# A change to a kernel

A Trainium2 kernel in raw Bass. Each change is traced through the code before it is run; then its result is given, and at the end why.

## The inputs

From the reference program:

~~~python
D_MODEL = 1024
BATCH = 1
SEQ = 512
DEPTH = 1
DN_HEADS = 4
DN_HEAD_DIM = 128
DN_WIDTH = DN_HEADS * DN_HEAD_DIM
CONV_WIDTH = 4
CHUNK = 64
SWA_HEADS = 8
SWA_KV_HEADS = 2
SWA_GROUP = SWA_HEADS // SWA_KV_HEADS
SWA_HEAD_DIM = 64
SWA_WIDTH = SWA_HEADS * SWA_HEAD_DIM
SWA_KV_WIDTH = SWA_KV_HEADS * SWA_HEAD_DIM
WINDOW = 128
MIX_WIDTH = DN_WIDTH + SWA_WIDTH
IN_SIZES = (3 * DN_WIDTH, DN_WIDTH, DN_HEADS, DN_HEADS, SWA_WIDTH, SWA_KV_WIDTH, SWA_KV_WIDTH)
IN_COLS = sum(IN_SIZES)
N_EXPERTS = 32
TOP_K = 4
D_FF = D_MODEL
SWIGLU_ALPHA = 1.702
SWIGLU_LIMIT = 7.0
MOE_BLOCK = 128
EPS = 1e-6
NEG = -1e30
DEPTH_2 = 2
GRID_W = 64
CTX_LEN = 256
Q_BLOCK = 128
ROPE_BASE = 10000.0
NEG_INF = -1e30
MLA_HEADS = 8
MLA_NOPE = 64
MLA_ROPE = 32
MLA_V = 64
MLA_Q_RANK = 256
MLA_KV_RANK = 256
GQA_HEADS = 8
GQA_KV_HEADS = 2
GQA_DIM = 64
WIN_HEADS = 8
WIN_KV_HEADS = 2
WIN_DIM = 64
CONV_CH = 512
CONV_K = 3
AB_MIX = MLA_HEADS * MLA_V + GQA_HEADS * GQA_DIM
AB_IN = sum(AB_SPLIT)
def setup_inputs(seed=0):
    out = dict(first_inputs(seed))
    for name, value in second_inputs(seed + 1).items():
        if name != "x":
            out[name + "_2"] = value
    return out
def setup_inputs(seed=0):
    import zlib
    import numpy as np
    out = dict(_drawn_inputs(seed))
    spreads = {}
    factors = {'norm1_w': 3.921,
     'dn_norm_w': 4.838,
     'q_norm_w': 8.0,
     'k_norm_w': 8.0,
     'sinks': 120.196,
     'b_router': 3.209,
     'b_up': 23.116,
     'b_down': 28.417,
     'mla_cq_gain_2': 8.0,
     'mla_ckv_gain_2': 3.037,
     'mla_q_gain_2': 8.0,
     'mla_k_gain_2': 8.0,
     'gqa_q_gain_2': 8.0,
     'gqa_k_gain_2': 8.0,
     'win_q_gain_2': 8.0,
     'win_k_gain_2': 8.0,
     'win_sink_2': 8.0,
     'norm2_w': 3.029}
    for name, (base, spread) in spreads.items():
        noise = np.random.default_rng([zlib.crc32(name.encode()), seed]).standard_normal(out[name].shape)
        drawn = base * np.exp(spread * noise) if base else spread * noise
        out[name] = jnp.asarray(drawn.astype(out[name].dtype))
    for name, factor in factors.items():
        out[name] = (out[name] * factor).astype(out[name].dtype)
    return out
~~~

## The kernel

This version passes the check below. Parts that the changes do not touch are left out, as marked.

~~~python
import numpy as np
import concourse.bass as bass
from concourse import mybir
from concourse.alu_op_type import AluOpType as ALU
from contextlib import ExitStack
F32 = mybir.dt.float32
I32 = mybir.dt.int32
U32 = mybir.dt.uint32
BF16 = mybir.dt.bfloat16
ACT = mybir.ActivationFunctionType
AX = mybir.AxisListType
EPS = 1e-6
# ... lines 13 to 27 left out
    def up(self, k=1):
        self.n += k
        return self.sem, k
    def now(self):
        return self.sem, self.n
    def at(self, n):
        return self.sem, self.base + n
    def here(self):
        self.base = self.n
def constants():
# ... lines 38 to 41 left out
    c0 = np.concatenate([eye, np.ones((128, 128))], 1)
    m1 = same & (p <= j)
    m2 = same & (p > j)
    cols = [m2, m1, same]
# ... lines 46 to 76 left out
def emit(nc, D, out, ctx):
# ... lines 78 to 85 left out
    mem = ctx.enter_context(nc.sbuf_tensor("mem", [128, WORDS], F32))
    PP = [ctx.enter_context(nc.psum_tensor(f"ps{i}", [128, 1024], F32)) for i in range(4)]
    PS = [PP[b // 2][:, (b % 2) * 512:(b % 2) * 512 + 512] for b in range(8)]
    top = [0]
    def alloc(*dims, dt=F32, at=None):
        n = int(np.prod(dims))
        if at is None:
            at = top[0]
            top[0] += n
        assert at + n <= WORDS, (at, n)
        v = mem[:, at:at + n]
        if dt != F32:
            v = v.bitcast(dt)
        if len(dims) == 2:
            v = v.rearrange("p (a b) -> p a b", b=dims[1])
        if len(dims) == 3:
            v = v.rearrange("p (a b c) -> p a b c", b=dims[1], c=dims[2])
        return v
    cst0 = alloc(256)
    ident, ones = cst0[:, 0:128], cst0[:, 128:256]
# ... lines 106 to 120 left out
    base = top[0]
# ... lines 122 to 131 left out
    done, bank, read = {}, {}, {}
# ... lines 133 to 136 left out
    def signal(name):
        if name not in signals:
            signals[name] = count(name)
        return signals[name]
# ... lines 141 to 162 left out
    def next_bank(e, key):
        turn[0] = (turn[0] + 1) % len(order)
        return fill(e, order[turn[0]], key)
    def emptied(key):
        c, n = read[key]
        return c.sem, n
    def empties(key):
        return read[key][0].up()
# ... lines 171 to 174 left out
    def transposes(e, items):
        for o, i in items:
            k = i.shape[0]
            r = e.transpose(o, i, ident[0:k, 0:k])
# ... lines 179 to 312 left out
        at = wide_at + (s - NSLOT) * 4096 if s < NSLOT_X - 1 else wide_at - 4096
        return mem[:, at:at + 4096] if s >= NSLOT else ring[:, s * 4096:(s + 1) * 4096]
    used, landed, before, taken, issued = {}, {}, {}, [0], [0]
# ... lines 316 to 318 left out
        before[n] = held.get(slot_of(n), -1)
# ... lines 320 to 358 left out
    top[0] = WORDS - 8192 - 5120 - 128
# ... lines 360 to 375 left out
    def pe_modulation(e):
# ... lines 377 to 388 left out
        for j in range(4):
            i = e.matmul(columns[:, :, j], modrow[:, j * 128:j * 128 + 128], ident[:, 0:128:32], start=True, stop=True)
# ... lines 391 to 400 left out
    def dve_modulation(e):
# ... lines 402 to 404 left out
        e.tensor_copy(cvec, cact[:, 0, :].unsqueeze(2).to_broadcast([128, 8, 32])).then_inc(*signal("cvec_spread").up())
# ... lines 406 to 417 left out
        e.tensor_scalar(xst[:, 0:4], xst[:, 0:4], 1.0 / 1024, EPS, ALU.mult, ALU.add).then_inc(*dve.up())
        done["x_mean"] = dve.now()
        e.wait_ge(*signal("root").at(1))
        e.reciprocal(xst[:, 0:4], xst[:, 0:4]).then_inc(*dve.up())
# ... lines 422 to 429 left out
    def act_modulation(e):
# ... lines 431 to 454 left out
        e.activation(xst[:, 0:4], xst[:, 0:4], ACT.Sqrt).then_inc(*signal("root").up())
# ... lines 456 to 479 left out
    top[0] = base
    MIX = alloc(8, 512)
    mark = top[0]
    alloc(10, 128)
    QKV = alloc(12, 512)
    ZT = alloc(4, 512)
    gsm = alloc(8, 16)
    g16, bet, eg, kd, bE, ngm = [gsm[:, i, :] for i in range(6)]
    sub = top[0]
    U = alloc(2, 515)
    swq = alloc(4, 512)
    swk = alloc(2, 512)
    swv = alloc(4, 128)
    BG = alloc(4, 8)
# ... lines 494 to 503 stand in the diff
    zero = alloc(128, at=WORDS - 4096 - 128)
    dmb = dma_count("mod_bias")
    dms = [dma_count(f"mod_row{i}") for i in range(2)]
    dz = dma_count("zero")
    def row_parts(r, j0, j1, bias, dst):
        chunks = lambda a: a.rearrange("(a n) -> a n", n=512)
        return slice(32 * j0 + r, 32 * (j1 - 1) + r + 1, 32), chunks(bias), chunks(dst)
    groups = [(0, [row_parts(0, 0, 4, D["b_ada"][0, 2048 * g:2048 * g + 2048], MOD[2048 * g:2048 * g + 2048])]) for g in range(1, 3)]
    for places in ([(0, 4, 0, 0)], [(0, 2, 0, 2048), (2, 4, 1, 0)], [(0, 4, 1, 1024)]):
        groups.append((1, [row_parts(r, j0, j1, D["mod_b_2"][l, c0:c0 + 512 * (j1 - j0)], MOD2[l][r, c0:c0 + 512 * (j1 - j0)])
                           for j0, j1, l, c0 in places for r in range(2)]))
    rows_stored = lambda n: 16 * sum(len(groups[q][1]) for q in range(n % 2, n + 1, 2))
    biases_in = lambda n: 16 * sum(len(groups[q][1]) for q in range(n + 1))
    def load_mod_biases(e, n):
        for rows, bias, dst in groups[n][1]:
            e.dma_start(mbias[rows, :], bias).then_inc(*dmb.up(16))
    M2, M1, BD = c1[:, 0, :], c1[:, 1, :], c1[:, 2, :]
    dk1 = dma_count("cst1b")
    gv, bv = [v.rearrange("p (a b) -> p a b", b=4) for v in (g16, bet)]
    sw_x = lambda i: swq[:, i, :] if i < 4 else swk[:, i - 4, :]
# ... lines 524 to 529 stand in the diff
            for n in range(16):
                if n % 4 == 0:
                    m, w = take()
                    w = x512(w)
                    e.wait_ge(*landed[m])
                o = next_bank(e, ("dn", n))
                products(e, o, [(w[:, k, n % 4 * 128:n % 4 * 128 + 128], H1[:, k, :]) for k in range(8)]).then_inc(*pe.up())
                done["dn", n] = pe.now()
                if n % 4 == 3:
                    used[m] = pe.now()
# ... lines 540 to 553 stand in the diff
                lo = max(n - 1, 0) * 128
                N = (n + 1) * 128 - lo
                o = next_bank(e, ("sw_s", h, n))
                e.matmul(o[:, 0:N], swq[p0:p0 + 64, h // 2, n * 128:n * 128 + 128], swk[p0:p0 + 64, kv, lo:lo + N],
                         start=True, stop=True).then_inc(*pe.up())
                done["sw_s", h, n] = pe.now()
        def turn_probs(h):
            e.wait_ge(*probs.at(h + 1))
            for n in range(4):
                o = next_bank(e, ("sw_t", h, n))
                transposes(e, [(o[:, k * 128:k * 128 + 128], lg_of(h)[:, n, k * 128:k * 128 + 128])
                               for k in ((0, 1) if n else (1,))]).then_inc(*pe.up())
                done["sw_t", h, n] = pe.now()
        def values(h):
            p0, kv = 64 * (h % 2), h // 4
            o = next_bank(e, ("sw_v", h))
            e.wait_ge(*emptied(("sw_t", h, 3)))
            for kt in (0, 2, 1, 3):
                N = 256 if kt < 3 else 128
                i = e.matmul(o[p0:p0 + 64, kt * 128:kt * 128 + N], swv[:, kt, kv * 64:kv * 64 + 64], pt_of(h)[:, kt, 0:N],
                             start=(kt == 0), stop=(kt == 3))
            i.then_inc(*pe.up())
            done["sw_v", h] = pe.now()
        m, w = take()
        w = x512(w)
        e.wait_ge(*landed[m])
        e.wait_ge(*d1.at(16))
        for i in range(4):
            o = next_bank(e, ("sw_x", i))
            products(e, o, [(w[:, k, i * 128:i * 128 + 128], H1[:, k, :]) for k in range(8)]).then_inc(*pe.up())
# ... lines 584 to 589 stand in the diff
        e.wait_ge(*landed[m])
        for i in range(4, 6):
            o = next_bank(e, ("sw_x", i))
            n0 = 8 + (i - 4) * 128
# ... lines 594 to 599 stand in the diff
            products(e, o[:, 8:136], [(H1[:, k, i * 128:i * 128 + 128], w[:, k, 264:392]) for k in range(8)]).then_inc(*pe.up())
# ... lines 601 to 615 stand in the diff
                scores(h + 1)
            next(filler, None)
            turn_probs(h)
            next(filler, None)
            values(h)
# ... lines 621 to 628 stand in the diff
                    u, y = n % 2, QKV[:, n, :]
                    e.wait_ge(*emptied(("dn", n)))
                    for j in range(4):
                        cw = VF[:, r_cw + j * 12 + n:r_cw + j * 12 + n + 1]
                        uv = U[:, u, j:j + 512]
                        if j == 0:
                            e.tensor_scalar(y, uv, cw, None, ALU.mult).then_inc(*dve.up())
                        else:
                            e.wait_ge(*dve.now())
                            e.scalar_tensor_tensor(y, uv, cw, y, ALU.mult, ALU.add).then_inc(*dve.up())
                    done["conv", n] = dve.now()
# ... lines 640 to 664 stand in the diff
                e.wait_ge(*dbo.at(48))
            for a in range(3):
                e.tensor_copy(BH[0:NEXP, a, :], BI[0:NEXP, :]).then_inc(*dve.up())
                if a < 2:
                    e.wait_ge(*dve.now())
                    e.tensor_tensor(BI[0:NEXP, :], BI[0:NEXP, :], BH[0:NEXP, a, :], ALU.subtract).then_inc(*dve.up())
                    e.wait_ge(*dve.now())
            done["biases", half] = dve.now()
        def scores(h):
            lg, m = lg_of(h), sm[:, h % 2, :]
            sk = sinkr[:, h:h + 1]
            for n in range(4):
                N = 256 if n else 128
                e.wait_ge(*done["sw_s", h, n])
# ... lines 679 to 687 left out
            e.tensor_scalar(m[:, 0:4], m[:, 0:4], sk, -1.0, ALU.max, ALU.mult).then_inc(*dve.up())
            done["sw_max", h] = dve.now()
            e.wait_ge(*signal("sw_exp").at(h + 1))
            e.tensor_tensor(m[:, 12:16], m[:, 4:8], m[:, 8:12], ALU.add).then_inc(*dve.up())
            e.wait_ge(*dve.now())
            e.reciprocal(m[:, 16:20], m[:, 12:16]).then_inc(*dve.up())
            e.wait_ge(*dve.now())
            for n in range(4):
                kl = slice(0 if n else 128, 256)
                i = e.tensor_scalar(lg[:, n, kl], lg[:, n, kl], m[:, 16 + n:17 + n], None, ALU.mult)
            i.then_inc(*signal("sw_probs").up())
        split_biases(0)
        for i in range(4):
            if i % 2 == 0:
# ... lines 702 to 719 stand in the diff
        g.then_inc(*dve.up())
        done["gate_sum"] = dve.now()
        e.wait_ge(*signal("gate_exp").at(1))
        e.tensor_scalar(ngm, ngm, 1.0, None, ALU.add).then_inc(*dve.up())
        done["gate_one"] = dve.now()
        e.wait_ge(*signal("gate_ln").at(1))
        e.scalar_tensor_tensor(g16, g16, 0.0, ngm, ALU.max, ALU.add).then_inc(*dve.up())
        e.wait_ge(*dve.now())
        e.tensor_scalar(g16, g16, -1.0, None, ALU.mult).then_inc(*dve.up())
        e.wait_ge(*dve.now())
        for i in range(4):
            g = e.tensor_tensor(gv[:, i, :], gv[:, i, :], rows4[:, 8:12], ALU.mult)
# ... lines 732 to 737 stand in the diff
        e.wait_ge(*dk1.at(16))
        e.wait_ge(*signal("neg_set").at(2))
        scores(0)
        e.wait_ge(*dbo.at(96))
        for h in range(8):
            p0 = 64 * (h % 2)
            if h < 7:
                scores(h + 1)
            next(filler, None)
            next(filler, None)
            e.wait_ge(*done["sw_v", h])
            e.tensor_copy(MIX[p0:p0 + 64, 4 + h // 2, :], bank["sw_v", h][p0:p0 + 64, :]).then_inc(*empties(("sw_v", h)))
# ... lines 750 to 756 stand in the diff
                if n >= 12:
                    e.activation(ZT[:, n - 12, :], bank["dn", n], ACT.Silu).then_inc(*empties(("dn", n)))
                else:
# ... lines 760 to 766 stand in the diff
                    e.wait_ge(*done["conv", n])
                    e.activation(QKV[:, n, :], QKV[:, n, :], ACT.Silu).then_inc(*act.up())
# ... lines 769 to 777 stand in the diff
                e.wait_ge(*done["sw_x", i])
                e.activation(sw_x(i), bank["sw_x", i], ACT.Copy).then_inc(*empties(("sw_x", i)))
            e.wait_ge(*emptied(("sw_x", i)))
            if i >= 2:
                e.wait_ge(*done["sw_sum", i - 2])
# ... lines 783 to 789 stand in the diff
            for n in range(4):
                kl = slice(0 if n else 128, 256)
                e.activation(lg[:, n, kl], lg[:, n, kl], ACT.Exp, bias=m[:, n:n + 1], accum_out=m[:, 4 + n:5 + n])
            e.activation(m[:, 8:12], m[:, 0:4], ACT.Exp, bias=sinkr[:, h:h + 1]).then_inc(*signal("sw_exp").up())
        for i in range(4):
            sw_square(i)
            if i:
                sw_root(i - 1)
        for i in range(4, 6):
            sw_square(i)
            sw_root(i - 1)
        sw_root(5)
        e.wait_ge(*emptied(("abv", 3)))
        e.activation(bv, BG[:, :, 4:8], ACT.Sigmoid).then_inc(*act.up())
# ... lines 804 to 832 left out
    def pool_mixer(e):
# ... lines 834 to 836 left out
        e.memset(mbias, 0.0).then_inc(*pool.up())
        e.tensor_copy(cvec[:, 0], cact[:, 0, :].unsqueeze(2).to_broadcast([128, 8, 32])).then_inc(*pool.up())
        for r in range(2):
            e.tensor_copy(cvec[:, 1, :, r:32:2], cact[:, 1 + r, :].unsqueeze(2).to_broadcast([128, 8, 16])).then_inc(*pool.up())
        done["cvec"] = pool.now()
        e.wait_ge(*done["cvec"])
        load_mod_biases(e, 0)
        e.memset(U[:, :, 0:3], 0.0).then_inc(*signal("u_zero").up())
        e.wait_ge(*done["biases", 0])
        for c, n in ((0, 0), (1024, 512), (2048, 1024)):
            e.dma_start(BIASD[:, :, c:c + 512], BH[0:NEXP, :, n:n + 512]).then_inc(*dbo.up(16))
        e.wait_ge(*dbo.now())
        e.dma_start(BI[0:NEXP, 0:512], D["b_up"][0, :, 1536:2048]).then_inc(*dbj.up(16))
        e.dma_start(BI[0:NEXP, 512:1536], D["b_down"][0]).then_inc(*dbj.up(16))
# ... lines 851 to 859 stand in the diff
    pool_mixer(nc.gpsimd)
    load_on(nc.sync, n_exp + NSLOT)
    meet()
    next_stage()
    def mod_steps():
        for n in range(len(groups)):
            for q in range(4):
                for k in range(2):
                    yield n, q, k
    def pe_mods(e):
        e.wait_ge(*done["cvec"])
        for n, q, k in mod_steps():
            if q == 0 and k == 0:
                o = fill(e, 2, ("om", n))
# ... lines 874 to 905 left out
    top[0] = sub
# ... lines 907 to 910 left out
    chunk_at = top[0]
# ... lines 912 to 916 left out
    assert top[0] <= mods_at
    units_of = lambda hp: [(a * 4 + i, 2 * hp + a, i) for a in range(2) for i in range(4)]
    tok = lambda i: slice(i * 128, i * 128 + 128)
    uv = lambda h, i: MIX[:, h, tok(i)]
    wt = lambda h, i: KB[:, h * 4 + i, :]
    dk = lambda h, i: QKV[:, 4 + h, tok(i)]
    aq = lambda h, i: QKV[:, 8 + h, tok(i)]
# ... lines 924 to 927 left out
        def at(place):
            p = places.index(place)
            if scan and (p < 7 or p % 4):
                steps(scan)
            steps(mods, at_places.get(place, 0))
# ... lines 933 to 937 left out
    def pe_chunks(e, hp, at):
        at("begin")
        for n, h, i in units_of(hp):
            gm = GM[:, n % 4, :]
            o = next_bank(e, ("gd", hp, n))
# ... lines 943 to 950 left out
        def turn_l(n):
            o = next_bank(e, ("lt", hp, n))
# ... lines 953 to 955 left out
        for n, h, i in units_of(hp):
            kT, qT = QKV[:, 4 + h, tok(i)], QKV[:, h, tok(i)]
            o = next_bank(e, ("vk", hp, n))
            transposes(e, [(o[:, 0:128], QKV[:, 8 + h, tok(i)]), (o[:, 128:256], kT)]).then_inc(*pe.up())
            done["vk", hp, n] = pe.now()
            o = next_bank(e, ("kk", hp, n))
# ... lines 962 to 970 left out
        for lv in range(1, 6):
            for n in range(8):
                o = next_bank(e, ("x1", hp, lv, n))
# ... lines 974 to 982 left out
            for n in range(8):
                o = next_bank(e, ("x2", hp, lv, n))
# ... lines 985 to 993 left out
        for n, h, i in units_of(hp):
            e.wait_ge(*emptied(("x2", hp, 5, n)))
            o = next_bank(e, ("u", hp, n))
            e.matmul(o[:, 0:128], XX[:, n, 128:256], uv(h, i), start=True, stop=True).then_inc(*pe.up())
            done["u", hp, n] = pe.now()
            o = next_bank(e, ("w", hp, n))
# ... lines 1000 to 1007 left out
    def dve_chunks(e, hp, at):
# ... lines 1009 to 1022 left out
        for n, h, i in units:
# ... lines 1024 to 1032 left out
            if n % 4 == 3:
                xl, zl = XX[:, n - 3:n + 1, 0:128], ZZ[:, n - 3:n + 1, :]
                e.wait_ge(*done["l", hp, n])
                e.tensor_tensor(xl, zl, c1[:, 9, :].unsqueeze(1).to_broadcast([128, 4, 128]), ALU.mult).then_inc(*dve.up())
                e.wait_ge(*dve.now())
                e.tensor_tensor(xl, ident.unsqueeze(1).to_broadcast([128, 4, 128]), xl, ALU.subtract).then_inc(*signal("x_left").up())
            if n % 2:
                at(f"k{n}")
        for lv in range(1, 6):
# ... lines 1042 to 1046 left out
            if lv < 5:
                for n, h, i in units[2 * lv - 2:2 * lv]:
                    q = e.tensor_tensor(QKV[:, h, tok(i)], QKV[:, h, tok(i)], EE[:, n, 256:384], ALU.mult)
                q.then_inc(*dve.up())
                done["q", hp] = dve.now()
            for n in range(8):
                e.wait_ge(*done["x2", hp, lv, n])
                x = slice(0 if lv < 5 else 128, 256)
# ... lines 1055 to 1099 left out
    def pool_chunks(e, hp, at):
# ... lines 1101 to 1104 left out
        for n, h, i in units_of(hp):
            if n >= 4 or hp:
                e.wait_ge(*(done["gd", hp, n - 4] if n >= 4 else done["x1", hp - 1, 5, n + 4]))
            e.tensor_scalar(GM[:, n % 4, 128:256], ones, g16[:, i * 4 + h:i * 4 + h + 1], None, ALU.mult).then_inc(*signal("gm_g").up())
            if n % 4 == 3:
                at(f"g{n}")
        for n in range(8):
# ... lines 1112 to 1114 left out
            e.tensor_tensor(XX[:, n, 128:256], ident, XX[:, n, 128:256], ALU.subtract).then_inc(*signal("x_right").up())
# ... lines 1116 to 1126 left out
    def pe_scan(e, hp):
# ... lines 1128 to 1130 left out
        for i in range(8):
            n_, hf = i // 2, 64 * (i % 2)
            hs = slice(hf, hf + 64)
# ... lines 1134 to 1144 left out
            for a in range(2):
# ... lines 1146 to 1149 left out
                pairs = ([(sb, QKV[:, h, i * 64:i * 64 + 64])] if i else []) + [(vn[hs, :], aq(h, n_)[hs, hs])]
# ... lines 1151 to 1155 left out
        o = next_bank(e, ("o_sum", hp))
        for a in range(2):
            e.wait_ge(*signal("o_squared").at(2 * hp + a + 1))
            for k in range(4):
                m = e.matmul(o[:, 4 * a + k:4 * a + k + 1], osq(hp)[:, a, tok(k)], ones[:, 0:1], start=True, stop=True)
# ... lines 1161 to 1166 left out
        for a in range(2):
            o = next_bank(e, ("o_scale", hp, a))
            for k in range(4):
                m = e.matmul(o[:, tok(k)], orn[:, hp, 4 * a + k:4 * a + k + 1].to_broadcast([128, 128]), ident, start=True, stop=True)
# ... lines 1171 to 1173 left out
    def dve_scan(e, hp):
        ws = lambda a: PS[a][:, 0:128]
        ko = lambda a: PS[a][:, 128:256]
        for i in range(8):
            n_, hf = i // 2, 64 * (i % 2)
            hs = slice(hf, hf + 64)
# ... lines 1180 to 1199 left out
        for a in range(2):
            e.wait_ge(*emptied(("o", hp, 7)))
            e.scalar_tensor_tensor(MIX[:, 2 * hp + a, :], QKV[:, 2 * hp + a, :], VF[:, r_dn:r_dn + 1], ZT[:, 2 * hp + a, :],
# ... lines 1203 to 1207 left out
        e.tensor_scalar(r, bank["o_sum", hp][:, 0:8], 1.0 / 128, EPS, ALU.mult, ALU.add).then_inc(*empties(("o_sum", hp)))
        yield
        yield
        e.wait_ge(*signal("root").at(hp + 1))
        e.reciprocal(r, r).then_inc(*signal("o_scale").up())
# ... lines 1213 to 1220 left out
    def act_scan(e, hp):
        for i in range(8):
            yield
            e.wait_ge(*done["o", hp, i, 1])
            e.activation(QKV[:, 2 * hp:2 * hp + 2, i * 64:i * 64 + 64], bank["o", hp, i][:, 0:128].rearrange("p (a n) -> p a n", n=64),
                         ACT.Copy).then_inc(*empties(("o", hp, i)))
            yield
        for a in range(2):
            e.wait_ge(*emptied(("o", hp, 7)))
            e.activation(osq(hp)[:, a, :], QKV[:, 2 * hp + a, :], ACT.Square).then_inc(*signal("o_squared").up())
# ... lines 1231 to 1233 left out
        e.activation(orn[:, hp, :], orn[:, hp, :], ACT.Sqrt).then_inc(*signal("root").up())
# ... lines 1235 to 1247 left out
    def pe_out1_begin(e):
# ... lines 1249 to 1252 left out
        for i, b in enumerate((3, 4, 5, 7)):
            o = fill(e, b, ("out1", 0, i))
            for ks in ((4, 5, 6), (7, 0, 1)):
                products(e, o, [(MIX[:, k, tok(i)], x512(w)[:, k, :]) for k in ks], start=(ks[0] == 4), stop=False)
                yield
    X = alloc(4, 1024, at=WORDS - 4096)
    top[0] = chunk_at
# ... lines 1260 to 1264 left out
    out1_at = top[0]
# ... lines 1266 to 1290 left out
    for j in range(NXB):
        nc.sync.dma_start(YD[(NMAIN + j) * 128:(NMAIN + j + 1) * 128, :].rearrange("p (a n) -> p a n", n=128),
                          zero.unsqueeze(1).to_broadcast([128, 8, 128])).then_inc(*dz.up(16))
# ... lines 1294 to 1311 left out
    top[0] = mark
# ... lines 1313 to 1316 left out
    assert top[0] <= chunk_at
    top[0] = out1_at
# ... lines 1319 to 1342 left out
    bc = lambda v, n: v.unsqueeze(1).to_broadcast([128, n, 32])
    wide = lambda v: v.unsqueeze(2).to_broadcast([128, 32, 32])
    def pe_project(e, src, tcs, tag, between=None, begun=None):
        for c in range(2):
# ... lines 1347 to 1352 left out
            for i in tcs:
                if c == 0 and begun:
                    o, ks = bank[tag, c, i], (2, 3)
                else:
                    o, ks = next_bank(e, (tag, c, i)), range(8)
# ... lines 1358 to 1376 left out
    def pe_out1(e):
        def turn_h2(i):
            for g in range(2):
                o = next_bank(e, ("h2t", i, g))
# ... lines 1381 to 1383 left out
        def logits(i):
            o = next_bank(e, ("logit", i))
# ... lines 1386 to 1400 left out
        for l in range(2):
            o = next_bank(e, ("later", l))
# ... lines 1403 to 1405 left out
        o = next_bank(e, "ranks")
        e.wait_ge(*signal("masks").at(1))
        products(e, o[:, 0:128], [(ones, BF[:, 0:4, :]), (U_, MM)])
        products(e, o[:, 128:160], [(ones, BF[:, 4, :])]).then_inc(*pe.up())
        done["ranks"] = pe.now()
        o = next_bank(e, "rows")
# ... lines 1412 to 1416 left out
    def dve_out1(e):
        h2_made = signal("h2_made")
        def h2_rows(i):
            st = small[:, 8 + i:9 + i]
            e.wait_ge(*signal("h2_squared").at(i + 1))
            e.tensor_scalar(st, st, 1.0 / 1024, EPS, ALU.mult, ALU.add).then_inc(*dve.up())
            done["h2_mean", i] = dve.now()
            e.wait_ge(*signal("root").at(i + 1))
            e.reciprocal(st, st).then_inc(*dve.up())
# ... lines 1426 to 1503 left out
        chain(e.tensor_tensor_scan(CS, ones[:, 0:32], NX, 0.0, ALU.mult, ALU.add))
# ... lines 1505 to 1540 left out
        chain(e.reciprocal(gs[:, 8:12], gs[:, 4:8]))
# ... lines 1542 to 1549 left out
    def act_out1(e):
        for i in range(4):
# ... lines 1552 to 1555 left out
            e.activation(st, st, ACT.Sqrt).then_inc(*signal("root").up())
# ... lines 1557 to 1578 left out
    top[0] = base
# ... lines 1580 to 1585 left out
    assert top[0] <= XC_at
# ... lines 1587 to 1670 left out
        at, copied = acts_of(L, i, half)
# ... lines 1672 to 1697 left out
    def dve_swiglu(e, L, i):
# ... lines 1699 to 1701 left out
        for n in range(2):
            c = slice(n * 512, n * 512 + 512)
            e.tensor_scalar(T1[:, c], PS[n], 7.0, None, ALU.min).then_inc(L.glu, 1)
        for n in range(2):
            c = slice(n * 512, n * 512 + 512)
# ... lines 1707 to 1726 left out
        at = Y[:, (a + 1) % 2, :] if b else ACTT
        e.tensor_copy(at[:, h * 512:h * 512 + 512], PS[5]).then_inc(L.a_copied, 1)
    def act_gate(e, L, i):
        if i:
            e.wait_ge(L.acted, i)
        for n in range(2):
            c = slice(n * 512, n * 512 + 512)
# ... lines 1734 to 1759 left out
    assert top[0] <= XC_at - 1027 and slot_of(n_first + 1) == 1
    cst = [small[:, 12 + i:13 + i] for i in range(2)]
    ctx_squared, ctx_root, ctx_normed = [signal(n) for n in ("ctx_squared", "ctx_root", "ctx_normed")]
    def act_ctx_rows(e, i):
# ... lines 1764 to 1766 left out
        e.activation(cst[i], cst[i], ACT.Sqrt).then_inc(*ctx_root.up())
    def dve_ctx_rows(e, i):
# ... lines 1769 to 1771 left out
        e.tensor_scalar(cst[i], cst[i], 1.0 / 1024, EPS, ALU.mult, ALU.add).then_inc(*dve.up())
        done["ctx_mean", i] = dve.now()
        e.wait_ge(*ctx_root.at(i + 1))
        e.reciprocal(cst[i], cst[i]).then_inc(*dve.up())
# ... lines 1776 to 1998 left out
    top[0] = base
    mark = top[0]
# ... lines 2001 to 2007 left out
    assert top[0] <= XC_at
# ... lines 2009 to 2022 left out
    def dve_adaln_rows(e, l, i, n, XN):
        st = small[:, 8 + i:9 + i]
        e.wait_ge(*signal("rows_squared").at(n + 1))
        e.tensor_scalar(st, st, 1.0 / 1024, EPS, ALU.mult, ALU.add).then_inc(*dve.up())
        done["rows_mean", l, i] = dve.now()
        e.wait_ge(*signal("rows_root").at(n + 1))
        e.reciprocal(st, st).then_inc(*dve.up())
        e.wait_ge(*dve.now())
        e.tensor_scalar(XN[:, n % 2, :], xrow(i), st, None, ALU.mult).then_inc(*signal("rows_normed").up())
    def act_adaln_rows(e, l, i, n, XN, older):
# ... lines 2033 to 2037 left out
        e.activation(st, st, ACT.Sqrt).then_inc(*signal("rows_root").up())
    def pe_adaln_turn(e, l, i, xn, ready):
        e.wait_ge(*ready)
        for g in range(2):
            o = next_bank(e, ("ht", l, i, g))
# ... lines 2043 to 2047 left out
    def act_adaln_turn(e, l, i, HT):
        mul, add = modulation_of(l, i)
        e.wait_ge(*done["turn", l, i, 0])
        for k in range(4):
            m = e.activation(HT[:, k, tok(i)], bank["ht", l, i, 0][:, k * 128:k * 128 + 128], ACT.Identity,
                             bias=add[:, k:k + 1], scale=mul[:, k:k + 1])
        m.then_inc(*empties(("ht", l, i, 0)))
    def dve_adaln_turn(e, l, i, HT):
        mul, add = modulation_of(l, i)
        e.wait_ge(*done["turn", l, i, 1])
        for k in range(4, 8):
            m = e.tensor_scalar(HT[:, k, tok(i)], bank["ht", l, i, 1][:, (k - 4) * 128:(k - 3) * 128], mul[:, k:k + 1], add[:, k:k + 1],
                                ALU.mult, ALU.add)
        m.then_inc(*empties(("ht", l, i, 1)))
    def dve_scales(e, l):
        m2 = mod2F[:, l, :].rearrange("p (r a) -> p r a", a=24)
        e.tensor_scalar(mp.rearrange("p (r a) -> p r a", a=8), m2[:, :, 8:16], 1.0, None, ALU.add).then_inc(*dve.up())
# ... lines 2065 to 2072 left out
    def head_scale(e, x, H, d, gain, scale, st):
        x3 = x.rearrange("p (h d) -> p h d", d=d)
        e.wait_ge(*dve.now())
        e.tensor_tensor(x3, x3, st.unsqueeze(2).to_broadcast([128, H, d]), ALU.mult).then_inc(*dve.up())
        yield
        e.wait_ge(*dve.now())
        e.scalar_tensor_tensor(x3, x3, scale, gain.unsqueeze(1).to_broadcast([128, H, d]), ALU.mult, ALU.mult).then_inc(*dve.up())
    def rope(e, x, H, d, off, r, i, big):
# ... lines 2081 to 2083 left out
        wide = lambda c: c.rearrange("p (a r) -> p a r", r=r).unsqueeze(1).to_broadcast([128, H, 2, r])
# ... lines 2085 to 2100 left out
    def pe_pairs_t(e, tag, src, H, tcs):
        for h in range(H // 2):
            for g in range(0, len(tcs), 4):
                part = tcs[g:g + 4]
                o = next_bank(e, (tag, h, g))
# ... lines 2106 to 2113 left out
    def pe_twice_t(e, tag, src, H, tcs):
        for h in range(H):
            for g in range(0, len(tcs), 4):
                part = tcs[g:g + 4]
                o = next_bank(e, (tag, h, g))
# ... lines 2119 to 2127 left out
    def rows_product(e, HT, w, n0, n, i, key):
        o = next_bank(e, key)
        products(e, o[:, 0:n], [(HT[:, k, tok(i)], w[:, k, n0:n0 + n]) for k in range(8)]).then_inc(*pe.up())
        done[key] = pe.now()
    def features_product(e, HT, w, n0, lo, n, key):
        o = next_bank(e, key)
        products(e, o[:, 0:n], [(w[:, k, n0:n0 + 128], HT[:, k, lo:lo + n]) for k in range(8)]).then_inc(*pe.up())
        done[key] = pe.now()
# ... lines 2136 to 2139 left out
    def pe_layer1(e):
# ... lines 2141 to 2149 left out
        m2, w2 = take()
        w1, w2 = x512(w1), x512(w2)
        e.wait_ge(*landed[m1])
        e.wait_ge(*landed[m2])
# ... lines 2154 to 2160 left out
        used[m1] = used[m2] = pe.now()
# ... lines 2162 to 2168 left out
        def cq_sums(a):
            e.wait_ge(*signal("cq_squared").at(2 * (a + 1)))
            for lo, n in span:
                o = next_bank(e, ("cq_sum", a, lo))
                products(e, o[:, 0:n], [(ones, cq_sq[:, i, lo:lo + n]) for i in range(2)]).then_inc(*pe.up())
# ... lines 2174 to 2190 left out
    def dve_layer1(e):
# ... lines 2192 to 2238 left out
        e.tensor_scalar(stats[:, 0:60], stats[:, 0:60], 1.0 / 64, EPS, ALU.mult, ALU.add).then_inc(*dve.up())
        done["gqa_mean"] = dve.now()
        e.wait_ge(*signal("root").at(1))
        e.reciprocal(stats[:, 0:60], stats[:, 0:60]).then_inc(*dve.up())
# ... lines 2243 to 2245 left out
        for a in range(2):
            for q, (lo, n) in enumerate(span):
# ... lines 2248 to 2250 left out
                e.tensor_scalar(r, bank["cq_sum", a, lo][:, 0:n], 1.0 / 256, EPS, ALU.mult, ALU.add).then_inc(*empties(("cq_sum", a, lo)))
            for q, (lo, n) in enumerate(span):
                r = cq_rs[:, lo:lo + n]
                e.wait_ge(*signal("root").at(2 + 2 * a + q))
                e.reciprocal(r, r).then_inc(*dve.up())
# ... lines 2256 to 2264 left out
    def act_layer1(e):
# ... lines 2266 to 2290 left out
        e.activation(stats[:, 0:60], stats[:, 0:60], ACT.Sqrt).then_inc(*signal("root").up())
# ... lines 2292 to 2295 left out
        for a in range(2):
# ... lines 2297 to 2300 left out
            for lo, n in span:
                e.wait_ge(*emptied(("cq_sum", a, lo)))
                e.activation(cq_rs[:, lo:lo + n], cq_rs[:, lo:lo + n], ACT.Sqrt).then_inc(*signal("root").up())
# ... lines 2304 to 2390 left out
    def dve_attention(e, A, PB, filler, rate, ahead_of_end=None):
# ... lines 2392 to 2411 left out
        def scale(x):
# ... lines 2413 to 2419 left out
            e.reciprocal(m[:, 3:4], m[:, 1:2]).then_inc(*dve.up())
# ... lines 2421 to 2472 left out
    half = lambda h: slice(64 * (h % 2), 64 * (h % 2) + 64)
# ... lines 2474 to 2489 left out
    top[0] = GR_at
    LQ, LK, LV = [alloc(4, 768), R(0, 4, 768)], [[alloc(2, 768), alloc(2, 768)], [LK1, R(3072, 2, 768)]], [alloc(6, 256), GKV]
    QA, KA = alloc(2, 384), alloc(2, 384)
    assert top[0] <= WORDS - 4096
# ... lines 2494 to 2496 left out
    def latent_order():
        for pair in range(3):
# ... lines 2499 to 2503 left out
            yield "root", pair
# ... lines 2505 to 2523 left out
    def pe_latent(e, hh):
        for what, i in latent_order():
            if what == "pause":
                yield
            elif what == "q":
# ... lines 2529 to 2531 left out
                products(e, o[:, 0:384], [(CQ[:, k, tok(i)], wq[:, k, hh * 384:hh * 384 + 384]) for k in range(2)]).then_inc(*pe.up())
                done["lq", hh, i] = pe.now()
            elif what == "kv":
                o = fill(e, 7, ("lkv", hh, i))
                products(e, o, [(CQ[:, 2 + k, tok(i)], wkv[:, k, hh * 512:hh * 512 + 512]) for k in range(2)]).then_inc(*pe.up())
# ... lines 2537 to 2548 left out
    def dve_latent(e, hh):
        for what, i in latent_order():
# ... lines 2551 to 2560 left out
            elif what == "root":
                e.wait_ge(*dve.now())
                e.tensor_scalar(stats[:, 0:16], stats[:, 0:16], 1.0 / 96, EPS, ALU.mult, ALU.add).then_inc(*dve.up())
                done["latent_mean", hh, i] = dve.now()
            elif what == "inverse":
                e.wait_ge(*signal("root").at(i + 1))
                e.reciprocal(stats[:, 0:16], stats[:, 0:16]).then_inc(*dve.up())
# ... lines 2568 to 2577 left out
    def act_latent(e, hh):
        for what, i in latent_order():
# ... lines 2580 to 2593 left out
            elif what == "root":
                e.wait_ge(*done["latent_mean", hh, i])
                e.activation(stats[:, 0:16], stats[:, 0:16], ACT.Sqrt).then_inc(*signal("root").up())
# ... lines 2597 to 2599 left out
            elif what == "turn_q":
                e.wait_ge(*done["turn_q", hh, i])
                e.activation(LQ[hh][0:96, :, tok(i)], PS[7][0:96, :].rearrange("p (h n) -> p h n", n=128), ACT.Copy).then_inc(*empties(("turn_q", hh, i)))
            elif what == "turn_k":
                e.wait_ge(*done["turn_k", hh, i])
                for a in range(2):
                    m = e.activation(LK[hh][a][0:96, :, tok(i)], PS[7][0:96, a * 256:a * 256 + 256].rearrange("p (h n) -> p h n", n=128), ACT.Copy)
                m.then_inc(*empties(("turn_k", hh, i)))
    def pool_latent(e, hh):
        for what, i in latent_order():
            if what == "kv":
                if i >= 2:
                    e.wait_ge(*done["turn_k", hh, i - 2])
                e.tensor_copy(KA[:, i % 2, :].rearrange("p (h d) -> p h d", d=96)[:, :, 64:96],
                              KR[:, i, :].unsqueeze(1).to_broadcast([128, 4, 32])).then_inc(*signal("kr_copied").up())
# ... lines 2615 to 2642 left out
    top[0] = mark
# ... lines 2644 to 2646 left out
    top[0] = mark + 6144
# ... lines 2648 to 2650 left out
    assert top[0] <= mark + 14016
# ... lines 2652 to 2714 left out
    def dve_layer2(e):
# ... lines 2716 to 2730 left out
        e.tensor_scalar(stats[:, 0:44], stats[:, 0:44], 1.0 / 64, EPS, ALU.mult, ALU.add).then_inc(*dve.up())
        done["win_mean"] = dve.now()
        e.wait_ge(*signal("root").at(1))
        e.reciprocal(stats[:, 0:44], stats[:, 0:44]).then_inc(*dve.up())
# ... lines 2735 to 2760 left out
    def act_layer2(e):
# ... lines 2762 to 2767 left out
        e.activation(stats[:, 0:44], stats[:, 0:44], ACT.Sqrt).then_inc(*signal("root").up())
# ... lines 2769 to 2878 left out
~~~

## The check

Each version is built for the chip and then run in the instruction-level simulator with its race detector on. The run must end, and the outputs must be finite and agree with the reference within bounds. A version can fail by a data race, a semaphore race, a deadlock, NaN or inf, wrong values, a read of memory that it has not written, or a refusal by the build. The simulator fills memory that was never written with NaN and refuses most reads of bytes that still belong to an earlier tile. The race detector takes semaphore waits and drains, with what follows from them, as order. Queue order serves between TensorE's matmuls and transposes, except in the row-tile case below; on another engine it does not order a compute instruction's write after an earlier compute instruction's read, whatever the distance. It also counts as data races, when nothing orders them, two engines on one PSUM bank and 32-partition quadrant, reads included; two matmuls from different row tiles of one tiling mode into one bank and quadrant; and two Pool instructions in which different Q7 cores both read or both write the same 16 partitions, the cores being counted from each operand's start partition. A wait on an engine's compute instruction covers its earlier compute instructions. Most reads of SBUF or PSUM bytes last written under another tensor's name are refused, padding included.

## Change 1, to the kernel above

~~~diff
--- before.py
+++ after.py
@@ -494,10 +494,11 @@
     swb = alloc(8, 256)
     LG_at = top[0]
     tmp = alloc(2, 512)
-    rs = alloc(2, 512)
-    LG = alloc(2, 4 * 256, at=LG_at)
+    top[0] = LG_at
+    LG = alloc(2, 4 * 256)
     PT = alloc(2, 4 * 256)
     sm = alloc(2, 24)
+    swst, l2st, half4 = alloc(6, 8), alloc(8, 4), alloc(4)
     mods_at = WORDS - 4096 - 128 - 2048
     assert top[0] <= mods_at
     mbias, mrow, cvec = alloc(512, at=mods_at), alloc(2, 512, at=mods_at + 512), alloc(2, 8, 32, at=mods_at + 1536)
@@ -524,6 +525,7 @@
     lg_of = lambda h: LG[:, h % 2, :].rearrange("p (a b) -> p a b", b=256)
     pt_of = lambda h: PT[:, h % 2, :].rearrange("p (a b) -> p a b", b=256)
     u_of = lambda n: U[:, n % 2, 3:515]
+    tok = lambda i: slice(i * 128, i * 128 + 128)
     def pe_mixer(e):
         sw_squared, probs = signal("sw_squared"), signal("sw_probs")
         def delta():
@@ -540,14 +542,35 @@
                 if 1 <= n <= 8:
                     o = next_bank(e, ("l2", n - 1))
                     e.wait_ge(*signal("dn_squared").at(n))
-                    e.matmul(o, ones, u_of(n - 1), start=True, stop=True).then_inc(*pe.up())
+                    for t in range(4):
+                        i = e.matmul(o[:, t:t + 1], u_of(n - 1)[:, tok(t)], ones[:, 0:1], start=True, stop=True)
+                    i.then_inc(*pe.up())
                     done["l2", n - 1] = pe.now()
+                if 2 <= n <= 9:
+                    m2 = n - 2
+                    o = next_bank(e, ("l2_spread", m2))
+                    e.wait_ge(*signal("l2_inverse").at(m2 + 1))
+                    for t in range(4):
+                        i = e.matmul(o[:, tok(t)], l2st[:, m2, t:t + 1].to_broadcast([128, 128]), ident, start=True, stop=True)
+                    i.then_inc(*pe.up())
+                    done["l2_spread", m2] = pe.now()
                 yield
         def sw_sum(i):
             o = next_bank(e, ("sw_sum", i))
             e.wait_ge(*sw_squared.at(i + 1))
-            e.matmul(o, BD, tmp[:, i % 2, :], start=True, stop=True).then_inc(*pe.up())
+            for t in range(4):
+                m = e.matmul(o[:, 2 * t:2 * t + 2], tmp[:, i % 2, tok(t)], BD[:, 0:128:64], start=True, stop=True)
+            m.then_inc(*pe.up())
             done["sw_sum", i] = pe.now()
+        def sw_spread(i):
+            o = next_bank(e, ("sw_spread", i))
+            e.wait_ge(*signal("sw_inverse").at(i + 1))
+            for t in range(4):
+                for a in range(2):
+                    m = e.matmul(o[64 * a:64 * a + 64, tok(t)], swst[:, i, 2 * t + a:2 * t + a + 1].to_broadcast([128, 64]), ident,
+                                 start=True, stop=True)
+            m.then_inc(*pe.up())
+            done["sw_spread", i] = pe.now()
         def scores(h):
             p0, kv = 64 * (h % 2), h // 4
             for n in range(4):
@@ -584,6 +607,8 @@
             done["sw_x", i] = pe.now()
             if i:
                 sw_sum(i - 1)
+            if i > 1:
+                sw_spread(i - 2)
         used[m] = done["sw_x", 3]
         m, w = take()
         w = x512(w)
@@ -594,6 +619,7 @@
             products(e, o, [(w[:, k, n0:n0 + 128], H1[:, k, :]) for k in range(8)]).then_inc(*pe.up())
             done["sw_x", i] = pe.now()
             sw_sum(i - 1)
+            sw_spread(i - 2)
         for i in range(4):
             o = next_bank(e, ("abv", i))
             products(e, o[:, 0:8], [(H1[:, k, i * 128:i * 128 + 128], w[:, k, 0:8]) for k in range(8)])
@@ -601,15 +627,18 @@
             done["abv", i] = pe.now()
         used[m] = pe.now()
         sw_sum(5)
+        sw_spread(4)
         filler = delta()
         next(filler)
+        sw_spread(5)
         next(filler)
         o = next_bank(e, "cums")
         e.wait_ge(*signal("gates").at(1))
         e.matmul(o[:, 0:16], M1, g16, start=True, stop=True)
         e.matmul(o[:, 16:32], M2, g16, start=True, stop=True).then_inc(*pe.up())
         done["cums"] = pe.now()
-        e.wait_ge(*signal("sw_normed").at(6))
+        for i in range(6):
+            e.wait_ge(*emptied(("sw_spread", i)))
         scores(0)
         for h in range(8):
             if h < 7:
@@ -621,8 +650,6 @@
         for _ in filler:
             pass
     def dve_mixer(e):
-        root = signal("root")
-        order_of_root = {}
         def delta():
             for n in range(16):
                 if n < 12:
@@ -640,25 +667,24 @@
                 if 1 <= n <= 8:
                     m = n - 1
                     e.wait_ge(*done["l2", m])
-                    e.tensor_scalar(u_of(m), bank["l2", m], 1.0, EPS, ALU.mult, ALU.add).then_inc(*empties(("l2", m)))
-                    e.wait_ge(*root.at(7 + m))
-                    e.reciprocal(u_of(m), u_of(m)).then_inc(*dve.up())
-                    e.wait_ge(*dve.now())
+                    e.tensor_scalar(l2st[:, m, :], bank["l2", m][:, 0:4], 1.0, EPS, ALU.mult, ALU.add).then_inc(*empties(("l2", m)))
+                if 2 <= n <= 9:
+                    m = n - 2
+                    e.wait_ge(*done["l2_spread", m])
                     f = 128.0 ** -0.5 if m < 4 else 1.0
-                    e.scalar_tensor_tensor(QKV[:, m, :], QKV[:, m, :], f, u_of(m), ALU.mult, ALU.mult).then_inc(*dve.up())
-                    done["l2n", m] = dve.now()
+                    e.scalar_tensor_tensor(QKV[:, m, :], QKV[:, m, :], f, bank["l2_spread", m], ALU.mult, ALU.mult).then_inc(*empties(("l2_spread", m)))
                 yield
+        def sw_inverse(i):
+            r = swst[:, i, :]
+            e.wait_ge(*done["sw_sum", i])
+            e.tensor_scalar(r, bank["sw_sum", i][:, 0:8], 1.0 / 64, EPS, ALU.mult, ALU.add).then_inc(*empties(("sw_sum", i)))
+            e.wait_ge(*signal("root").at(i + 1))
+            e.reciprocal(r, r).then_inc(*signal("sw_inverse").up())
         def sw_norm(i):
-            x, r = sw_x(i), rs[:, i % 2, :]
-            e.wait_ge(*done["sw_sum", i])
-            if i >= 2:
-                e.wait_ge(*signal("sw_normed").at(i - 1))
-            e.tensor_scalar(r, bank["sw_sum", i], 1.0 / 64, EPS, ALU.mult, ALU.add).then_inc(*empties(("sw_sum", i)))
-            e.wait_ge(*root.at(i + 1))
-            e.reciprocal(r, r).then_inc(*dve.up())
-            e.wait_ge(*dve.now())
+            x = sw_x(i)
             g = VF[:, r_qn:r_qn + 1] if i < 4 else VF[:, r_kn:r_kn + 1]
-            e.scalar_tensor_tensor(x, x, g, r, ALU.mult, ALU.mult).then_inc(*signal("sw_normed").up())
+            e.wait_ge(*done["sw_spread", i])
+            e.scalar_tensor_tensor(x, x, g, bank["sw_spread", i], ALU.mult, ALU.mult).then_inc(*empties(("sw_spread", i)))
         def split_biases(half):
             e.wait_ge(*(dbj.at(32) if half else dbi.at(16)))
             if half:
@@ -702,18 +728,22 @@
                 e.wait_ge(*done["sw_x", i])
                 e.tensor_copy(sw_x(i), bank["sw_x", i]).then_inc(*empties(("sw_x", i)))
             if i:
-                sw_norm(i - 1)
+                sw_inverse(i - 1)
+            if i > 1:
+                sw_norm(i - 2)
         for i in range(4, 6):
             if i % 2 == 0:
                 e.wait_ge(*done["sw_x", i])
                 e.tensor_copy(sw_x(i), bank["sw_x", i]).then_inc(*empties(("sw_x", i)))
-            sw_norm(i - 1)
+            sw_inverse(i - 1)
+            sw_norm(i - 2)
         split_biases(1)
         for i in range(4):
             e.wait_ge(*done["abv", i])
             e.tensor_copy(BG[:, i, :], bank["abv", i][:, 0:8])
             e.tensor_copy(swv[:, i, :], bank["abv", i][:, 8:136]).then_inc(*empties(("abv", i)))
-        sw_norm(5)
+        sw_inverse(5)
+        sw_norm(4)
         e.wait_ge(*emptied(("abv", 3)))
         for i in range(4):
             g = e.tensor_tensor(gv[:, i, :], BG[:, i, 0:4], rows4[:, 4:8], ALU.add)
@@ -732,6 +762,7 @@
         g.then_inc(*signal("gates").up())
         filler = delta()
         next(filler)
+        sw_norm(5)
         next(filler)
         e.wait_ge(*emptied("cums"))
         e.tensor_tensor(bE, bet, eg, ALU.mult).then_inc(*dve.up())
@@ -750,7 +781,6 @@
         for _ in filler:
             pass
     def act_mixer(e):
-        root = signal("root")
         def delta():
             for n in range(16):
                 e.wait_ge(*done["dn", n])
@@ -760,7 +790,7 @@
                     if n < 2:
                         e.wait_ge(*signal("u_zero").at(1))
                     elif n < 10:
-                        e.wait_ge(*done["l2n", n - 2])
+                        e.wait_ge(*done["l2", n - 2])
                     else:
                         e.wait_ge(*done["conv", n - 2])
                     e.activation(u_of(n), bank["dn", n], ACT.Copy).then_inc(*empties(("dn", n)))
@@ -769,9 +799,6 @@
                     if n < 8:
                         e.wait_ge(*act.now())
                         e.activation(u_of(n), QKV[:, n, :], ACT.Square).then_inc(*signal("dn_squared").up())
-                if 1 <= n <= 8:
-                    e.wait_ge(*emptied(("l2", n - 1)))
-                    e.activation(u_of(n - 1), u_of(n - 1), ACT.Sqrt).then_inc(*root.up())
                 yield
         def sw_square(i):
             if i % 2:
@@ -783,7 +810,7 @@
             e.activation(tmp[:, i % 2, :], sw_x(i), ACT.Square).then_inc(*signal("sw_squared").up())
         def sw_root(i):
             e.wait_ge(*emptied(("sw_sum", i)))
-            e.activation(rs[:, i % 2, :], rs[:, i % 2, :], ACT.Sqrt).then_inc(*root.up())
+            e.activation(swst[:, i, :], swst[:, i, :], ACT.Sqrt).then_inc(*signal("root").up())
         def scores(h):
             lg, m = lg_of(h), sm[:, h % 2, :]
             e.wait_ge(*done["sw_max", h])
@@ -851,9 +878,14 @@
         e.wait_ge(*done["biases", 1])
         for c, n in ((2560, 0), (512, 512), (1536, 1024)):
             e.dma_start(BIASD[:, :, c:c + 512], BH[0:NEXP, :, n:n + 512]).then_inc(*dbo.up(16))
-        e.wait_ge(*signal("sw_normed").at(6))
+        e.wait_ge(*done["sw_sum", 5])
         for u in range(2):
             e.memset(LG[:, u, 0:128], NEG).then_inc(*signal("neg_set").up())
+        e.memset(half4, -0.5).then_inc(*pool.up())
+        e.wait_ge(*pool.now())
+        for m in range(8):
+            e.wait_ge(*emptied(("l2", m)))
+            e.tensor_tensor(l2st[:, m, :], l2st[:, m, :], half4, ALU.pow).then_inc(*signal("l2_inverse").up())
     pe_mixer(nc.tensor)
     dve_mixer(nc.vector)
     act_mixer(nc.scalar)
~~~

### Trace

1. Hunks in order.
   - Allocation: `rs` goes. `tmp` (1024 words) stays at `LG_at`, `LG` (2048) overlays it, and `swst` (6x8), `l2st` (8x4), `half4` (4) follow `sm`.
   - `tok` is added.
   - PE `delta`: `l2` becomes four one-column matmuls, and `l2_spread` is new at n = 2..9.
   - PE `sw_sum` writes 8 columns; `sw_spread` is new, on rotating banks. Calls are inserted, and the `sw_normed` wait becomes six bank waits.
   - DVE: `sw_norm` splits into `sw_inverse` and `sw_norm`; `l2` goes to `l2st`.
   - ACT: the l2 Sqrt is gone, the wait on `l2n` becomes `l2`, and `sw_root` works on `swst`.
   - Pool: its wait becomes `sw_sum 5`; then `half4` memset and eight pow instructions.

2. Space. Before, `tmp` + `rs` = 2048 words and `LG` covered exactly them. Now `top` after `LG` is the same `LG_at + 2048`. Growth is 48 + 32 + 4 = 84 words (336 bytes). `WORDS` and `base` are left out, so no total can be formed; the printed `assert top[0] <= mods_at` guards it.

3. Does the `LG` overlay on `tmp` race? `LG[:, 0, 0:128]` is `tmp[:, 0, 0:128]`; `LG[:, 1]` starts at word 1024, past `tmp`. Pool waits `done["sw_sum", 5]`. PE issued that after `sw_sum(4)`, the last reader of `tmp[:, 0]`, and after waiting `sw_squared` 6, so ACT's last writes are over. DVE `scores(0)` comes after `neg_set` 2 and `sw_s`. Ordered.

4. `sw_sum` values. `tmp[:, i % 2, tok(t)]` is stationary [128, 128] and `BD[:, 0:128:64]` is [128, 2]: columns 0 and 64 of the 64-block mask `same`. Output row = token, column 2t + a = sum over half a. DVE reads 0:8, all written. `BD` is read no earlier than before, after `d1.at(16)`. Each matmul has `start=True` on its own columns; the Trainium skill's PSUM page states that the flag clears bits, not data, so earlier columns survive.

5. `sw_spread` values. The stationary operand is `swst[:, i, 2t+a]` broadcast to [128, 64], and the moving one `ident`: output [m, n] = r[n], on partitions 64a..64a+63, columns `tok(t)`. That is the right inverse for head half a. Both halves contract over 128 rows, so one row tile; the output halves sit in different quadrants. All 128 x 512 elements are written before DVE reads.

6. `swst` order. DVE `tensor_scalar` signals `empties(sw_sum i)`; ACT waits on it, does Sqrt, raises `root`; DVE waits `root.at(i + 1)`, does the reciprocal, raises `sw_inverse`; PE waits `i + 1`. Each i has its own 8 words, so no reuse. `x` in `sw_norm`: for even i DVE itself copied it, but the chain spread <- inverse <- sum <- `sw_squared` <- ACT's `emptied(sw_x i)` covers both that write and ACT's read.

7. Deadlock in the first phase?
   - i=0, 1: PE x0, x1, sum0. ACT sq0, sq1, root0. DVE copy0, inverse0.
   - i=2: PE x2, sum1, spread0 (needs inverse0). DVE copy2, inverse1 (needs sum1 and root1), norm0. ACT sq2 needs copy2, issued after inverse0, whose root0 precedes sq2. Progress.
   - i=5: PE x5, sum4, spread3; ACT sq5 copies x5 itself, then root4; DVE inverse4, norm3.
   - Tail: PE abv0..3, sum5, spread4, dn0, spread5, dn1, l2 0. DVE biases, abv copies, inverse5, norm4, gates, conv0, norm5, conv1, l2 0. spread5 needs inverse5, issued earlier; norm5 needs spread5, which PE issues before l2 0. ACT conv0's input copy waits only for dn0 and Pool's `u_zero`. No cycle among the printed lines.

8. Banks: do the 14 extra fills exhaust the rotation? `order` is left out. Taking eight banks, fills are x0=0 ... spread3=14, abv=15..18, sum5=19, spread4=20, dn0=21, spread5=22, dn1=23, l2 0=24, cums=25. sum5 reuses spread2, emptied by norm2; spread5 reuses spread3, emptied by norm3 before the biases. Later: sw_s 0 at 26..29, sw_s 1 at 30..33, dn2=34, l2 1=35, l2_spread 0=36, sw_t 0 37..40, dn3=41, l2 2=42, l2_spread 1=43, sw_v 0=44. 44 reuses 36, emptied in DVE n=2, and 43 reuses 35, emptied there too. Each new key has exactly one `empties`.

9. l2 loop by hand. n=1: PE waits `dn_squared` 1 and writes columns 0..3; DVE writes `l2st[:, 0, :]`. n=2: PE l2 1, then l2_spread 0, needing `l2_inverse` 1, which Pool gives after `emptied(l2 0)` from DVE n=1. DVE n=2: conv 2, l2 1, then the multiply by l2_spread 0. PE n=3 needs `dn_squared` 3, from conv 2, which DVE issues before those waits. Last: n=9 does l2_spread 7; 16 trips cover it. Pool reaches its loop after `done["biases", 1]` and `sw_sum 5`, neither of which needs l2.

10. Removed waits: `l2n`. ACT n overwrites `u_of(n - 2)` after `done["l2", n - 2]`. DVE no longer writes `u_of`; PE's read is what that signal covers, and conv n-2 preceded the square. For n=10, `conv` 8 covers it. In-place `QKV[:, m, :]` on DVE: l2_spread m follows `dn_squared`, hence the SiLU and the square's read of it. Closed.

11. PE `delta` keeps `m` from `take()` for `used[m]` three trips later; the new code uses `m2`, so it is not clobbered.

12. `root` now counts 6 in this stage; the scan waits `root.at(hp + 1)` relative to `base`, after `next_stage()`. The earlier 14 needed the same rebase, whose body is left out.

13. Pool operands: `half4` is memset and waited with `pool.now()`, then `tensor_tensor(..., ALU.pow)` on fp32 SBUF [128, 4]; no PSUM operand. The base is a sum of squares + EPS, positive, so x^-0.5 is finite. The Trainium skill does not say whether GpSimd takes pow in a tensor-tensor instruction; nothing printed contradicts it. DVE's new `scalar_tensor_tensor` has one PSUM input, within the limit the VectorE PSUM rule gives.

14. PE `scores(0)` waits all six `emptied(sw_spread i)`, so each `swq`/`swk` write is complete.

15. Weighing. No printed line shows a race, cycle or value error. The residual risks are the acceptance of pow on Pool and the 84 words of room. The riskiest access is ACT's overwrite of `u_of(n - 2)` with the weaker wait, closed by `e.wait_ge(*done["l2", n - 2])` with DVE's rows moved to `l2st`. The forecast is a pass.

Verdict before the run: it passes the check (chance of passing: 86 in 100).

### Result

The version passed the check. It also gave the right result on a Trainium2 chip.

## Why change 1 passed

A near version failed with a data race:

~~~text
RaceCondition: Single-core race (core 0)
WRITE(mem) without proper synchronization with prior op WRITE(mem) which is DVE instruction #231, but this WRITE is only synchronized with DVE instructions through #228.
Prior Instruction I-1332 : DVE TensorScalarPtr wait:S[dve_step]>=99 out=[dt.float32@mem_set+22899:[[32400, 128], [1, 128]]] in=[dt.float32@mem_set+22899:[[32400, 128], [1, 128]], dt.float32@mem_set+24859:[[32400, 128], [1, 1]]] op0=AluOpType.mult reverse0=False op1=AluOpType.bypass reverse1=False apply_transpose=False is_tensor_scalar_addr=False is_scalar_tensor_tensor=False is_tensor_tensor_scan=False negate_second_output=False 
[cut]
~~~

From that version to this one:

~~~diff
--- before.py
+++ after.py
@@ -495,5 +495,6 @@
     LG_at = top[0]
     tmp = alloc(2, 512)
-    LG = alloc(2, 4 * 256, at=LG_at)
+    top[0] = LG_at
+    LG = alloc(2, 4 * 256)
     PT = alloc(2, 4 * 256)
     sm = alloc(2, 24)
~~~

The allocation was the easiest place to break. `tmp = alloc(2, 512)` takes 1024 words, and `LG` (2048 words) overlays it. With `rs` removed, `top` stands at `LG_at + 1024` after `tmp`. The near version's `alloc(2, 4 * 256, at=LG_at)` does not move `top`, so `PT` starts at `LG_at + 1024`, on top of `LG[:, 1]`. The passing version sets `top[0] = LG_at` and lets `LG` advance it, so `PT` starts at `LG_at + 2048`. In the kernel before the change, `rs` supplied those 1024 words.

The message fits. The prior write covers 128 words at 22899, with its scalar at 24859, a distance of 1960. That is the normalising `tensor_scalar` of an odd head (head 1 is the first) at n = 0. Its output starts 1024 + 128 words past `LG_at`, and its scalar is `m[:, 16:17]` of the second `sm` row, 1024 + 2048 + 24 + 16 = 3112 past `LG_at`; 3112 - 1152 = 1960. Those output words are also `PT[:, 0]` words 128 to 255. The later write, likely head 6's copy of transposed probabilities into `pt_of(6)`, is synchronised only through DVE #228, not #231. Its instruction is cut and its code is left out.

The rule comes from `alloc` in the code: `at=` leaves `top` alone. The race report comes from the message.

The trace in hindsight. The forecast was right. Step 2 decided it: `top` after `LG` is still `LG_at + 2048`. It did not go on to say that this keeps `PT` off `LG[:, 1]`, and step 15 named the `u_of(n - 2)` overwrite as riskiest instead. The 84 words, the fills 0 to 44, the 14 added fills and the drop of `root` from 14 to 6 all recount. Step 8 assumed eight banks with `order` left out, step 12 rested on the unseen body of `next_stage()`, and step 2's room rested on unseen `WORDS` and `base`. The result settles that the allocation assert holds and that `ALU.pow` in Pool's `tensor_tensor` builds and gives the right result on the chip.

To carry over. When a buffer is removed from a region that another buffer overlays through an explicit address, recompute where the next automatic allocation starts, because `at=` does not advance `top` in this kernel.
